# A change to a kernel

A Trainium2 kernel in raw Bass. Each change is traced through the code before it is run; then its result is given, and at the end why.

## The inputs

From the reference program:

~~~python
D_MODEL = 1024
BATCH = 1
SEQ = 1024
DEPTH = 2
DEC_BATCH = 8
DEC_SEQ = 4
PAST_LEN = 512
PAGE_SIZE = 128
MIX_W = D_MODEL
A_W = MIX_W // 2
B_W = MIX_W // 2
C_W = MIX_W // 2
ATT_W = MIX_W // 2
CHUNK = 128
A_GROUPS = A_W // CHUNK
A_GROUP_W = A_W // A_GROUPS
CONV_W = 3
POOL_WINDOWS = (2, 4, 8, 16)
C_GROUPS = len(POOL_WINDOWS)
C_GROUP_W = C_W // C_GROUPS
POOL_HIST = max(POOL_WINDOWS) - 1
HEAD_DIM = 64
N_HEADS = ATT_W // HEAD_DIM
IDX_HEADS = 8
IDX_DIM = 64
TOPK_MAX = 256
Q_BLOCK = 128
ROPE_THETA = 500000.0
D_FF = ((8 * D_MODEL // 3 + 127) // 128) * 128
N_EVEN = (DEPTH + 1) // 2
N_ODD = DEPTH // 2
ALPHA = (2.0 * DEPTH) ** 0.25
BETA = (8.0 * DEPTH) ** -0.25
LN_EPS = 1e-5
ATT_SCALE = HEAD_DIM ** -0.5
E_U = 0
E_V = E_U + A_W
E_B = E_V + A_W
E_C = E_B + B_W
E_H = E_C + B_W
EVEN_COLS = E_H + B_W
O_P = 0
O_Q = O_P + C_W
O_K = O_Q + ATT_W
O_V = O_K + ATT_W
O_QI = O_V + ATT_W
O_KI = O_QI + IDX_HEADS * IDX_DIM
O_WI = O_KI + IDX_DIM
~~~

The reference program's inputs, by name, type and shape:

~~~text
x_prompt: float32 [1, 1024, 1024]
x_sample: float32 [8, 4, 1024]
state_b_conv: float32 [1, 8, 2, 512]
state_c_pool: float32 [1, 8, 15, 512]
cache_k: float32 [1, 40, 128, 8, 64]
cache_v: float32 [1, 40, 128, 8, 64]
cache_kidx: float32 [1, 40, 128, 64]
state_ffn_conv: float32 [2, 8, 2, 5632]
page_table: int32 [8, 4]
w_in_even: float32 [1, 1024, 2560]
a_ln_g: float32 [1, 512]
a_ln_b: float32 [1, 512]
a_ws: float32 [1, 4, 128, 128]
a_bs: float32 [1, 4, 128]
b_conv_w: float32 [1, 3, 512]
w_out_even: float32 [1, 1024, 1024]
w_in_odd: float32 [1, 1024, 2632]
c_w: float32 [1, 4, 128, 128]
c_scale: float32 [1, 512]
w_out_odd: float32 [1, 1024, 1024]
ln_mix_g: float32 [2, 1024]
ln_mix_b: float32 [2, 1024]
ffn_w_up: float32 [2, 1024, 5632]
ffn_conv_w: float32 [2, 3, 5632]
ffn_conv_b: float32 [2, 5632]
ffn_w_down: float32 [2, 2816, 1024]
ln_ffn_g: float32 [2, 1024]
ln_ffn_b: float32 [2, 1024]
~~~

## The kernel

This version passes the check below. Parts that the changes do not touch are left out, as marked.

~~~python
from contextlib import ExitStack
import concourse.bass as bass
from concourse import mybir
ALU = mybir.AluOpType
ACT = mybir.ActivationFunctionType
AXX = mybir.AxisListType.X
F32 = mybir.dt.float32
F32R = mybir.dt.float32r
BF16 = mybir.dt.bfloat16
I32 = mybir.dt.int32
U32 = mybir.dt.uint32
U16 = mybir.dt.uint16
I8 = mybir.dt.int8
P = 128
NP = 1024
SEQS, DEC = 8, 4
NS = SEQS * DEC
NT = NP + NS
# ... lines 19 to 22 left out
HEADS, HD = 8, 64
# ... lines 24 to 43 left out
GA, GB = 0, 1
HALF = 512
WID = (HALF, NT - HALF)
# ... lines 47 to 58 left out
F1A = I1B + 22
# ... lines 60 to 92 left out
S_DOTS, S_FIRST = 4, 20
# ... lines 94 to 122 left out
def dots_at(n, end):
# ... lines 124 to 129 left out
    if I1B + 19 <= n < F1A + DOTS67:
        return [24 + 2 * (n - I1B - 19)]
    if F1A + DOTS67 <= n < F1A + DOTS67 + 8:
        return [32 + 2 * (n - F1A - DOTS67)]
    return []
QUAD = SEQS // 2
def sample_at(n):
    a = n - F1A - S_FIRST
    return ([g for g in range(2) if a == (QUAD + 2, 2 * SEQS - QUAD - 1)[g]], [a - SEQS] if SEQS <= a < 2 * SEQS else [],
            [a] if 0 <= a < SEQS else [], [g for g in range(2) if a == QUAD * g + QUAD - 1])
def kept_at(n):
    a = n - F1A - S_FIRST
# ... lines 142 to 147 left out
FAR = -1.0e30
def build(nc, io):
    with ExitStack() as ctx:
        def sem(name):
            return ctx.enter_context(nc.semaphore(name))
# ... lines 153 to 160 left out
        def fixed(name, shape, dt):
            t = at(name, shape, dt, top[0])
            top[0] += size(shape, dt)
            return t
# ... lines 165 to 171 left out
        XH = fixed("XH", [P, KD, NT], F32R)
        xl_off = top[0]
        XL = fixed("XL", [P, KD, NT], F32R)
        XLF = at("XLF", [P, KD, NT], F32, xl_off)
        z_off = top[0]
        Z = fixed("Z", [P, KD, NT], F32)
        ring = top[0]
        top[0] += 3 * 8192
        RAW = [at(f"RAW{s}", [P, KD, P], F32, ring + 8192 * s) for s in range(3)]
        WL = [at(f"WL{s}", [P, KD, P], F32R, ring + 8192 * s) for s in range(3)]
        WH = [at(f"WH{s}", [P, KD, P], F32R, ring + 8192 * s + 4096) for s in range(3)]
        ident = fixed("ident", [P, P], F32)
        onesd = fixed("onesd", [P, P], F32)
        lnp = fixed("lnp", [P, 4, 2, KD], F32)
        epst = fixed("epst", [P, 1], F32)
        seed = fixed("seed", [P, 7], F32)
        ptab = fixed("ptab", [1, SEQS * PAGES], I32)
        stats = fixed("stats", [P, 3, 8], F32)
        wtok = fixed("wtok", [P, 9, HEADS], F32)
        G = top[0]
        END = nc.sbuf_usable_end
        ROW = NT * 4
        def piece(base, m):
            return base + m * ROW + HALF * 4
# ... lines 196 to 220 left out
        (HH0, HL0), h_end = region(H, ("HH0", [P, NB, WID[1]], F32R), ("HL0", [P, NB, WID[1]], F32R))
# ... lines 222 to 225 left out
        (fpar0, fhist, fst, carry0, hfB), fend = region(
            h_end, ("fpar0", [P, 2 * FC, 4], F32), ("fhist", [P, 2 * FC, SEQS, 2], F32), ("fst", [P, 2 * FC, 18], F32),
            ("carry0", [P, 2 * FC, 2], F32), ("hfB", [P, WID[1]], F32))
        (peA0, peA1, peA2, RQ0, RQ1, cw0, icnt, RCA, RSA, qfA0, qfA1, shA, wiA), e = region(
            H, *[(f"peA{j}", [P, PEXG[0]], F32) for j in range(3)], ("RQ0", [P, 4 * P], F32), ("RQ1", [P, 4 * P], F32),
            ("cw0", [P, 4, P], F32), ("icnt", [P, 4, 16], F32), ("RCA", [P, HALF], F32), ("RSA", [P, HALF], F32),
            ("qfA0", [P, HALF], F32), ("qfA1", [P, HALF], F32), ("shA", [P, HALF], F32), ("wiA", [HEADS, HALF], F32))
# ... lines 233 to 242 left out
        (QB_, QIB_), T0 = region(H, ("QB_", [P, 4, WID[1]], F32), ("QIB_", [P, 4, WID[1]], F32))
# ... lines 244 to 246 left out
        (RCB, RSB, qfB0, qfB1, shB, phist, pst, peB2), e = region(
            r0_off + 2 * NP * 4, ("RCB", [P, WID[1]], F32), ("RSB", [P, WID[1]], F32), ("qfB0", [P, WID[1]], F32),
            ("qfB1", [P, WID[1]], F32), ("shB", [P, WID[1]], F32), ("phist", [P, 4, SEQS, PH], F32), ("pst", [P, 4, 9, PH], F32),
# ... lines 250 to 276 left out
        (QIs, hsum, cmask, wrow), e = region(
            piece(x_off, 4), ("QIs", [P, SEQS, NS], F32), ("hsum", [P, 2, NS], F32), ("cmask", [NS, NS], F32),
            ("wrow", [P, 2], F32))
# ... lines 280 to 298 left out
        QBs = [at(f"QBs{c}", [P, SEQS * NS], F32, piece(z_off, 5 + c // 2) + c % 2 * SEQS * NS * 4) for c in range(4)]
# ... lines 300 to 322 left out
        def products(t):
            return (R if t >= 16 else RQ)[t % 2][:, 0:P * (3 + t // 8)]
# ... lines 325 to 368 left out
        wis = nc.dram_tensor("wi_rows", (SEQS, HEADS, DEC), F32, kind="Internal").ap()
        xb_rows = nc.dram_tensor("xb_rows", (P, KD, WID[1]), F32, kind="Internal").ap()
        pooled_rows = nc.dram_tensor("pooled_rows", (P, 4, WID[1]), F32, kind="Internal").ap()
# ... lines 372 to 378 left out
        turned, turn_evac = sem("turned"), sem("turned_emptied")
# ... lines 380 to 394 left out
        rope_in, l1_in, cw_in, phist_in, phist_set, pwin, pooled, pst_set, pst_out = (
            sem(n) for n in ("rope_tables_in", "l1_params_in", "c_weights_in", "pool_history_in", "pool_history_set",
                             "pool_window", "pooled", "pool_state_set", "pool_state_written"))
        za_set, xb_set, zb_in, pooled_in = (
            sem(n) for n in ("residual_a_set", "residual_b_set", "residual_b_in", "pooled_b_in"))
        xb_out = [sem("residual_b_out0"), sem("residual_b_out1")]
        pooled_out = [sem("pooled_b_out0"), sem("pooled_b_out1")]
        sv_kept, sv_turned = sem("sa_values_kept"), sem("sa_values_turned")
        weighted = sem("i_weighted")
        pool_zero = sem("pool_edge_cleared")
        shuf, shufs, rcos, roped = (sem(n) for n in ("rope_partner", "rope_sine", "rope_cosine", "rope_done"))
        cmm, c_hi, cevac = sem("c_multiplied"), sem("c_high"), sem("c_rest")
        wi_out, wi_in = sem("wi_rows_out"), sem("wi_rows_in")
        sconst_in, rep_in, qib_zero, qib_set, pt_in = (
            sem(n) for n in ("sample_consts_in", "sample_rows_in", "qib_cleared", "qib_set", "page_table_in"))
        kix_in = sem("index_pages_in")
        sdot, srelu, ssum, ssc_set, stop_, sidx_set, sb_set = (
            sem("s_" + n) for n in ("dots", "relu", "head_sums", "scores", "top", "last", "bias"))
        dot_mm, dot_relu, sc_acc, sc_barred, top_, mb_set, mb_early = (
            sem("i_" + n) for n in ("dots", "relu", "scores", "barred", "top", "bias", "causal_bias"))
        counted, proposed, small, placed = (sem("t_" + n) for n in ("counted", "proposed", "settled", "places"))
        page_in = [sem("pages_in0"), sem("pages_in1")]
        qb_zero, qb_set = sem("qb_cleared"), sem("qb_set")
# ... lines 418 to 430 left out
        def parts(row, hist=0):
            return [row[:, hist:hist + 2 * TW].rearrange("p (c t) -> p c t", c=2),
                    row[:, hist + 2 * TW:hist + NP],
                    sample_cols(row, hist, hist + DEC, DEC, NP)]
# ... lines 435 to 438 left out
        def group_parts(row, gr, hist):
            if gr == GA:
                return [row[:, hist:hist + HALF]]
            return [row[:, hist:hist + BC], row[:, hist + BC:hist + HALF], sample_cols(row, hist, hist + DEC, DEC)]
# ... lines 443 to 452 left out
        def ffn_place(pz):
            if pz == 2:
                return (extA0, extA1), (cvA0, cvA1), hfA, lambda q: HHA[q][:, :], lambda q: HLA[q][:, :]
            w = WID[pz % 2]
# ... lines 457 to 466 left out
        def _(sp):
# ... lines 468 to 478 left out
            for dst, name in ((lng[:, :], "lng"), (lnb[:, :], "lnb"), (wsT[:, :, :], "wsT"), (bd[:, :, :], "bd"),
                              (bsb[:, :, :], "bsb"), (bw[:, :, :], "bw"), (bh[:, :, :, :], "bh"), (lnp[:, :, :, :], "lnp")):
                sp.dma_start(dst, io[name]).then_inc(mix_in, 16)
# ... lines 482 to 498 left out
            for n in range(3, STEPS):
                load_slab(n)
                if I1B + 16 <= n < I1B + 22:
                    if n == I1B + 16:
                        sp.wait_ge(pt_in, 16)
# ... lines 504 to 524 left out
        def _(pe):
# ... lines 526 to 551 left out
            def turn(row, f):
                pe.wait_ge(consts_in, 16)
                for part in range(3):
                    pe.wait_ge(turn_evac, f + part + 1)
# ... lines 556 to 618 left out
            def weights_turn(gr):
# ... lines 620 to 624 left out
                pe.wait_ge(turn_evac, f + 2)
# ... lines 626 to 629 left out
            def values_turn_a(v):
                wait_emptied(pe, I1[0] + I_V + v)
                pe.wait_ge(turn_evac, max(27, 26 + v))
# ... lines 633 to 635 left out
            def values_turn_b(v):
# ... lines 637 to 639 left out
                pe.wait_ge(dot_relu, 24)
                if v >= 2:
                    pe.wait_ge(turn_evac, f)
# ... lines 643 to 645 left out
                pe.transpose(PS[0:NS, bank + 1, 0:P], row[:, HALF:WID[1]], ident[:, :]).then_inc(turned, 1)
            def sample_dots(s):
                o = PS[32 * (s % 4):32 * (s % 4) + 32, :, :]
                pe.matmul(o[:, 1, :], QIs[:, s, :], kix[s][:, :], start=True, stop=True)
                pe.matmul(o[:, 3, 0:NS], QIs[:, s, :], KI[:, NP:NT], start=True, stop=True).then_inc(sdot, 1)
            def sample_sums():
                pe.wait_ge(sconst_in, 48)
# ... lines 653 to 658 left out
            def dots(t):
                b = 2 + t // 8
                n = P * (b + 1)
                pe.wait_ge(dot_relu, t)
                if t == 0:
                    pe.wait_ge(roped, 7)
                if t == 16:
                    pe.wait_ge(roped, 20)
                    pe.wait_ge(ln_d, KD * 5)
                    pe.wait_ge(turn_evac, 32)
                if t == 24:
                    pe.wait_ge(turn_evac, 40)
                q0 = (b % 4) * P
                for a in range(0, n, 512):
                    w = min(512, n - a)
                    for j in range(2):
                        half = slice(64 * j, 64 * j + 64)
# ... lines 676 to 679 left out
            def sample_logits(s):
                g, x = s // QUAD, s % QUAD
                if s == 0:
                    pe.wait_ge(qb_set, 8)
                    pe.wait_ge(sb_set, 2)
                    pe.wait_ge(rep_in, 16 * SEQS)
# ... lines 686 to 725 left out
            def logits(es):
# ... lines 727 to 739 left out
                for a in range(0, n, 512):
                    w = min(512, n - a)
                    for x in es:
                        half, c = slice(64 * (x % 2), 64 * (x % 2) + 64), x % 8 // 2
# ... lines 744 to 790 left out
            def beside(n, end):
# ... lines 792 to 804 left out
                if (n, end) == (F1A + S_DOTS, 1):
                    pe.wait_ge(qib_set, 8)
# ... lines 807 to 847 left out
            def mixed(f):
                g, part = f // 3 - 4, f % 3
                pe.wait_ge(turn_evac, f + 1)
# ... lines 851 to 890 left out
        def _(act):
            for k in range(0, KD, 2):
                act.dma_start(Z[:, k, :], io["xT"][:, k, :]).then_inc(x_in[k], 16)
            def split_high(n):
                if n < STEPS:
                    kc = DEPTH_OF[n]
                    act.wait_ge(loaded[n % 3], 16 * (n // 3 + 1))
                    act.activation(WH[n % 3][:, 0:kc, :], RAW[n % 3][:, 0:kc, :], ACT.Copy).then_inc(w_hi, 1)
            split_high(0)
            for k in range(KD):
                act.wait_ge(x_in[k], 16)
                act.activation(XH[:, k, :], Z[:, k, :], ACT.Copy).then_inc(x_hi, 1)
            split_high(1)
            act.dma_start(ident[:, :], io["ident"]).then_inc(consts_in, 16)
            act.dma_start(ptab[:, :], io["ptab"]).then_inc(pt_in, 16)
# ... lines 906 to 923 left out
            def mix_high(g):
                act.wait_ge(gate_f, g + 1)
                act.activation(MH[:, g, :], mf[:, :], ACT.Copy).then_inc(mix_hi, 1)
            for jj in range(4):
# ... lines 928 to 938 left out
                act.activation(MH[:, 4 + jj, :], cf[:, :], ACT.Copy).then_inc(gated_hi, 1)
# ... lines 940 to 957 left out
            def norm_mean(q):
# ... lines 959 to 961 left out
                act.activation(by_bank(LNS[q][3][:, :], gr), wide(gr, norm_banks(q)[0]), ACT.Copy).then_inc(ln_a, 1)
# ... lines 963 to 967 left out
            def norm_out(q, m):
# ... lines 969 to 972 left out
                if q in NORM_FINAL:
                    act.activation(z, z, ACT.Identity, scale=gain, bias=shift).then_inc(ln_z, 1)
# ... lines 975 to 977 left out
                else:
                    act.activation(XLF[:, m, COL[gr]], z, ACT.Identity, scale=gain, bias=shift)
                    act.activation(XH[:, m, COL[gr]], z, ACT.Identity, scale=gain, bias=shift).then_inc(x_hi, 1)
            def hidden_high(pz, q, c):
# ... lines 982 to 985 left out
                act.activation(hh(q), hf[:, 0:WID[pz % 2]], ACT.Copy).then_inc(h_hi, 1)
            def ffn(pz, q_norm, blocks):
# ... lines 988 to 995 left out
                if pz == 2:
                    act.wait_ge(roped, 28)
# ... lines 998 to 1001 left out
                for n, nb, c0 in blocks:
                    if n == F0C:
                        act.wait_ge(cmm, 4)
                        act.wait_ge(roped, 15)
                        act.wait_ge(turned, 29)
                        act.wait_ge(sc_acc, 16)
                        act.wait_ge(pooled, 4)
                        act.wait_ge(pst_set, 4)
                    for q in range(nb):
                        c = c0 + q
                        for j in range(2):
# ... lines 1013 to 1016 left out
                            if s >= F1A + DOTS67:
# ... lines 1018 to 1023 left out
                            for dst, src_ in zip(group_parts(ext[j], gr, HIST), slot_parts(s)):
                                ins = act.activation(dst, src_, ACT.Copy)
                            if gr == GA:
                                act.wait_ge(hmul, FC * pz + c)
                                ins = act.activation(cv[j][:, 0:HALF], slot(s), ACT.Identity,
                                                     scale=fpar[:, 2 * c + j, 2:3], bias=fpar[:, 2 * c + j, 3:4])
# ... lines 1030 to 1032 left out
                            if j == 1:
                                act.wait_ge(conv_done, u + 2)
                                w = EXTG[gr] - HIST
                                if pz == 2 and c >= GATE_TANH:
                                    act.wait_ge(h_lo, FC * pz + c)
                                    act.activation(hfA[:, :], cv[0][:, 0:HALF], ACT.Tanh, scale=0.5).then_inc(silu_done, 1)
# ... lines 1039 to 1043 left out
                    for m in range(KD):
                        beside(n + m, 0)
                        ahead(n + m)
                        if n + m >= F1A + DOTS67:
# ... lines 1048 to 1050 left out
                        if c0 + nb == FC:
                            square(q_norm, m)
                        beside(n + m, 1)
                    if gr == GB and c0 + nb == FC:
                        act.wait_ge(st_done, 2 * FC * (pz + 1) + 2)
                        act.dma_start(io["o_fst"][layer], fst[:, :, :]).then_inc(fst_out, 16)
            def rectified(t):
                act.wait_ge(dot_mm, t + 1)
                if t == 0:
                    act.wait_ge(turn_evac, 27)
                if t == 16:
                    act.wait_ge(turn_evac, 32)
                    act.wait_ge(fst_out, 16)
                if t >= 2:
                    act.wait_ge(sc_acc, t - 1)
                act.activation(products(t), dots_of(t), ACT.Relu).then_inc(dot_relu, 1)
                act.wait_ge(dot_relu, t + 1)
                act.activation(products(t), products(t), ACT.Copy,
                               scale=wtok[:, 2 + t // 8, t % 8:t % 8 + 1]).then_inc(weighted, 1)
            def signs_of(k):
                if k == 0:
                    act.wait_ge(sc_barred, 6)
                    act.wait_ge(sdot, SEQS)
                else:
                    act.wait_ge(proposed, k)
                for x, b in enumerate((6, 7)):
                    out, total = signs[x][:, 0:P * (b + 1)], tk[:, CNT, x:x + 1]
                    if k == 0:
                        ins = act.activation(out, SC[b], ACT.Sign, accum_out=total)
                    elif k < 32:
                        ins = act.activation(out, SC[b], ACT.Sign, scale=tk[:, SG, x:x + 1], bias=tk[:, CAND, x:x + 1],
# ... lines 1082 to 1092 left out
            def sample_norm(g):
                act.wait_ge(ssump, g + 1)
                act.activation(sp_[:, :], sp_[:, :], ACT.Copy, scale=prc[:, g:g + 1]).then_inc(snorm, 1)
            def sample_turned(g):
# ... lines 1097 to 1099 left out
                act.activation(spt[:, :, :], PS[:, 3, :].rearrange("p (t r) -> p t r", t=4), ACT.Copy).then_inc(ste, 1)
                act.activation(sptn[:, :], PS[0:NS, 7 - 2 * g, P:2 * P], ACT.Copy).then_inc(ste, 1)
            def sample_kept(g):
# ... lines 1103 to 1105 left out
                act.activation(kept[:, :], sample_bank(g), ACT.Copy).then_inc(sv_kept, 1)
            def sample_out(g):
                act.wait_ge(sv_turned, g + 1)
                for h in range(HEADS):
                    half, c = slice(64 * (h % 2), 64 * (h % 2) + 64), h // 2
                    act.activation(atts[half, c, 16 * g:16 * g + 16].rearrange("p (s q) -> p s q", s=4),
                                   sample_bank(g)[half, 0:P].rearrange("p (s r) -> p s r", s=4)[:, :, DEC * h:DEC * h + DEC],
                                   ACT.Copy).then_inc(satt, 1)
            def exp(e):
# ... lines 1115 to 1118 left out
                if e == 33:
                    act.wait_ge(sc_acc, 48)
                if e >= 2:
                    act.wait_ge(atp, e - 1)
                act.activation(probs(e), logits_of(e), ACT.Exp, scale=-1.0, bias=nmx[:, j:j + 1], accum_out=psm[:, j:j + 1]).then_inc(aexp, 1)
            def norm_probs(e):
                act.wait_ge(asum, e + 1)
                act.activation(probs(e), probs(e), ACT.Copy, scale=prc[:, e % 2:e % 2 + 1]).then_inc(anorm, 1)
            def turned_probs(e):
# ... lines 1128 to 1133 left out
                dst = turned_probs_of(e)
# ... lines 1135 to 1138 left out
            def attended(e):
# ... lines 1140 to 1143 left out
                act.activation(XH[:, 4 + c, b * P:(b + 1) * P], attended_bank(e // 2), ACT.Copy).then_inc(ao_hi, 1)
            def c_kept(g, gr):
# ... lines 1146 to 1149 left out
                act.activation(by_bank(XH[:, g, COL[gr]], gr), wide(gr, bank), ACT.Copy, scale=csc[:, g:g + 1]).then_inc(c_hi, 1)
            def beside(n, end):
# ... lines 1152 to 1167 left out
                if end:
# ... lines 1169 to 1171 left out
                    done, back = kept_at(n)
# ... lines 1173 to 1188 left out
                if n == F1A + S_FIRST + 18 and end:
                    act.wait_ge(satt, 16)
                    for c in range(4):
                        act.activation(XH[:, 4 + c, NP:NT], atts[:, c, :], ACT.Copy).then_inc(ao_hi, 1)
# ... lines 1193 to 1197 left out
                if n == F1A + 55 and end:
# ... lines 1199 to 1201 left out
                    act.dma_start(Z[:, :, COL[GB]], xb_rows).then_inc(zb_in, 16)
# ... lines 1203 to 1206 left out
            def copied(n, i, scale=1.0):
                gr = GROUP_OF[n]
                act.wait_ge(mm_done, n + 1)
                act.activation(by_bank(qf[gr][i % 2][:, 0:WID[gr]], gr), slot(n), ACT.Copy, scale=scale).then_inc(evac_done[n % 2], 1)
# ... lines 1211 to 1213 left out
            def in1(gr):
                for i in range(22):
# ... lines 1216 to 1218 left out
                    if i == 1:
                        act.wait_ge(mm_done, n + 1)
                        act.activation(by_bank(wiT[gr][:, :], gr), slot(n, HEADS), ACT.Copy).then_inc(evac_done[n % 2], 1)
                        if gr == GB:
                            wait_emptied(act, n)
                            act.dma_start(wis.rearrange("s h q -> h s q"),
                                          wiB[:, HALF:WID[GB]].rearrange("p (s q) -> p s q", s=SEQS)).then_inc(wi_out, 16)
                    elif i < I_V:
                        if gr == GB and i == 0:
                            act.wait_ge(ln_d, KD * 4)
                        if i:
                            act.wait_ge(roped, 13 * gr + max(i, 3))
                        copied(n, i, HD ** -0.5 if i >= I_Q else 1.0)
                    elif i < I_P:
                        v = i - I_V
                        if v < 2:
                            act.wait_ge(roped, 13 * gr + i)
# ... lines 1236 to 1250 left out
                    if gr == GB:
                        if i == 3:
                            act.dma_start(io["o_k"][:, :, 0:HALF], K[:, :, 0:HALF]).then_inc(kv_out, 16)
                            act.wait_ge(turn_evac, 31)
# ... lines 1255 to 1286 left out
            for g in range(2):
                for x in range(QUAD):
                    act.dma_start(rep[:, g, :].rearrange("p (c s r) -> p c s r", c=4, s=QUAD)[:, :, x, :],
                                  io["rep"][:, QUAD * g + x, :].rearrange("p (c r) -> p c r", c=4)).then_inc(rep_in, 16)
# ... lines 1291 to 1294 left out
            tables(GB)
            in1(GB)
            act.wait_ge(mm_done, F1A)
            act.dma_start(iota[:, :], io["iota"]).then_inc(sconst_in, 16)
            act.dma_start(cmask[:, :], io["cmask"]).then_inc(sconst_in, 16)
            act.dma_start(hsum[:, :, :], io["hsum"]).then_inc(sconst_in, 16)
# ... lines 1301 to 1304 left out
            for g in range(4):
                c_kept(g, GB)
# ... lines 1307 to 1323 left out
        def _(pool):
            def split_rest(n):
                if n < STEPS:
                    kc = DEPTH_OF[n]
                    pool.wait_ge(w_hi, n + 1)
                    for k in range(0, kc, LOW_PIECE):
                        rows = slice(k, k + LOW_PIECE)
                        pool.tensor_tensor(WL[n % 3][:, rows, :], RAW[n % 3][:, rows, :], WH[n % 3][:, rows, :].bitcast(F32),
                                           ALU.subtract).then_inc(w_lo, 1)
            pool.memset(onesd[:, :], 1.0 / D)
            pool.memset(epst[:, :], EPS)
            pool.memset(bext[:, 0:HIST], 0.0).then_inc(bstd, 1)
            split_rest(0)
            split_rest(1)
            split_rest(2)
            pool.wait_ge(mix_in, 128)
            pool.affine_select(out=wsT[:, :, :], in_=wsT[:, :, :], pattern=[[0, 4], [1, P]], compare_op=ALU.is_ge,
                               fill=0.0, base=0, channel_multiplier=-1).then_inc(masked, 1)
            pool.affine_select(out=bd[:, :, :], in_=bd[:, :, :], pattern=[[0, 4], [1, NS]], compare_op=ALU.is_ge,
                               fill=0.0, base=0, channel_multiplier=-1).then_inc(masked, 1)
            for n in range(3, 12):
                split_rest(n)
            for jj in range(4):
                n = 8 + 3 * jj
                pool.wait_ge(bconv, jj + 1)
                pool.tensor_copy(sample_cols(bext, HIST, HIST + DEC, HIST + DEC, NP)[:, :, 0:HIST],
# ... lines 1350 to 1355 left out
                pool.tensor_copy(bst[:, jj, 2:18].rearrange("p (s q) -> p s q", s=SEQS),
                                 sample_cols(bext, HIST, HIST + DEC, 2, NP)).then_inc(bstd, 1)
# ... lines 1358 to 1364 left out
                    pool.wait_ge(ln_a, q + 1)
                    pool.wait_ge(sq_done, KD * (q + 1))
                    pool.wait_ge(zs_done, 7 * (q + 1))
                z = zrow(m, gr)
                pool.tensor_tensor(z, z, LNS[q][3][:, :], ALU.subtract).then_inc(ln_sub, 1)
            def score(t):
                b, h = 2 + t // 8, t % 8
                sc, r_ = SC[b], products(t)
                pool.wait_ge(weighted, t + 1)
                if t == 16:
                    pool.wait_ge(ln_sub, KD * 5)
                    pool.wait_ge(ln_rb, 5)
                if h == 0:
                    pool.tensor_copy(sc, r_).then_inc(sc_acc, 1)
                else:
                    pool.wait_ge(sc_acc, t)
                    pool.tensor_tensor(sc, sc, r_, ALU.add).then_inc(sc_acc, 1)
                if h == 7:
                    pool.wait_ge(sc_acc, t + 1)
                    diag = sc[:, b * P:(b + 1) * P]
                    pool.affine_select(out=diag, in_=diag, pattern=[[-1, P]], compare_op=ALU.is_ge,
                                       fill=BARRED, base=0, channel_multiplier=1).then_inc(sc_barred, 1)
            def beside(n, end):
                if (n, end) == (F1A + S_DOTS + 3, 0):
                    pool.wait_ge(sdot, SEQS)
                    for c in range(4):
                        pool.memset(QBs[c][:, :], 0.0).then_inc(qb_zero, 1)
                    pool.iota(place16[:, :], [[-1, NP]], base=NP, channel_multiplier=0,
                              allow_small_or_imprecise_dtypes=True).then_inc(placed, 1)
                if end:
                    for t in dots_at(n, 0):
# ... lines 1396 to 1405 left out
            def ffn(pz, blocks):
# ... lines 1407 to 1409 left out
                if gr == GA:
                    if pz == 0:
                        pool.wait_ge(mm_done, F0A)
                    else:
                        pool.wait_ge(roped, 28)
# ... lines 1415 to 1422 left out
                for n, nb, c0 in blocks:
                    for x in range(2 * nb):
# ... lines 1425 to 1429 left out
                        if gr == GB:
# ... lines 1431 to 1434 left out
                            pool.tensor_copy(sample_cols(ext[j], HIST, HIST + DEC, HIST + DEC)[:, :, 0:HIST],
# ... lines 1436 to 1439 left out
                        else:
                            pool.tensor_copy(fst[:, local, 0:2], ext[j][:, HALF:HALF + HIST])
                            pool.tensor_copy(fst[:, local, 2:18].rearrange("p (s q) -> p s q", s=SEQS),
                                             sample_cols(ext[j], HIST, HIST + DEC, 2)).then_inc(st_done, 1)
# ... lines 1444 to 1448 left out
            def in1(gr):
                for i in range(22):
# ... lines 1451 to 1453 left out
                    if gr == GA and i == 5:
                        pool.memset(MB01[:, :], 0.0).then_inc(mb_early, 1)
                        pool.wait_ge(mb_early, 1)
                        for a in (0, 2 * P):
                            ins = pool.affine_select(out=MB01[:, a:a + P], in_=MB01[:, a:a + P], pattern=[[-1, P]],
                                                     compare_op=ALU.is_ge, fill=FAR, base=0, channel_multiplier=1)
                        ins.then_inc(mb_early, 1)
                    if gr == GA and 9 <= i < 9 + KD:
                        m = i - 9
                        pool.tensor_tensor(zrow(m, GA), XH[:, m, COL[GA]].bitcast(F32), XL[:, m, COL[GA]].bitcast(F32),
                                           ALU.add).then_inc(za_set, 1)
                    if gr == GB and 3 <= i < 3 + KD:
# ... lines 1466 to 1470 left out
                        pool.tensor_tensor(spill[m % 2][:, :], XH[:, m, COL[GB]].bitcast(F32), XL[:, m, COL[GB]].bitcast(F32),
                                           ALU.add).then_inc(xb_set, 1)
                    if i >= I_P:
# ... lines 1474 to 1481 left out
                        if gr == GB:
# ... lines 1483 to 1487 left out
                            pool.tensor_copy(sample_cols(row, PH, PH + DEC, PH + DEC)[:, :, 0:PH],
# ... lines 1489 to 1492 left out
                        else:
                            pool.wait_ge(phist_set, g + 1)
                            pool.tensor_copy(pst[:, g, 0, :], row[:, HALF:HALF + PH])
                            pool.tensor_copy(pst[:, g, 1:9, :], sample_cols(row, PH, PH + DEC, PH)).then_inc(pst_set, 1)
                    beside(n, 1)
            projection(O0[0])
            projection(O0[1])
            ffn(0, ffn_blocks(0))
            ffn(1, ffn_blocks(1)[0:1])
            in1(GA)
            ffn(1, ffn_blocks(1)[1:])
            projection(O1A)
            in1(GB)
            pool.wait_ge(mm_done, F1A)
            pool.memset(QIs[:, :, :], 0.0).then_inc(qib_zero, 1)
            ffn(2, ffn_blocks(2))
            projection(O1B)
            for m in range(KD):
                norm_centred(6, m)
            ffn(3, ffn_blocks(3))
            for m in range(KD):
                norm_centred(7, m)
        @block.vector
        def _(dve):
# ... lines 1517 to 1520 left out
            dve.memset(seed[:, 4:5], 0.0).then_inc(turn_evac, 2)
            dve.memset(seed[:, 5:6], 0.0).then_inc(roped, 2)
# ... lines 1523 to 1526 left out
            for v in range(4):
                cols = slice(v * P, (v + 1) * P)
                for part in range(3):
                    f = 3 * v + part
                    dve.wait_ge(turned, f + 1)
                    if part < 2:
                        dve.tensor_copy(vtok[:, 4 * part:4 * part + 4, cols],
                                        turn_bank(f).rearrange("p (b c) -> p b c", b=4)).then_inc(turn_evac, 1)
                    else:
                        dve.tensor_copy(vtoks[:, cols], turn_bank(f)[0:NS, 0:P]).then_inc(turn_evac, 1)
            dve.wait_ge(turn_evac, 14)
# ... lines 1538 to 1558 left out
            for t in range(9):
                a, w = vblock(t)
                dve.wait_ge(vln, 11 + t + 1)
                dve.tensor_tensor(a, a, lnb[0:w, :], ALU.add).then_inc(vnorm, 1)
# ... lines 1563 to 1565 left out
            def mixed(f):
# ... lines 1567 to 1570 left out
                if part < 2:
                    o = mf[:, part * 512:(part + 1) * 512].rearrange("p (b t) -> p b t", b=4)
                    dve.tensor_tensor(o, turn_bank(f).rearrange("p (b t) -> p b t", b=4),
                                      bsb[:, g, None, :].to_broadcast([P, 4, P]), ALU.add).then_inc(turn_evac, 1)
                    return
                o = mf[:, NP:NT].rearrange("p (s q) -> p s q", s=SEQS)
                dve.tensor_tensor(o, turn_bank(f)[:, 0:NS].rearrange("p (s q) -> p s q", s=SEQS),
                                  bsb[:, g, None, 0:DEC].to_broadcast([P, SEQS, DEC]), ALU.add).then_inc(turn_evac, 1)
                dve.wait_ge(turn_evac, 2 + f + 1)
# ... lines 1580 to 1587 left out
            def first_tap(row, out, w, taps_w, tap_sem, value):
                if len(taps_w) == 4:
                    dve.tensor_scalar(out, row[:, 2:2 + w], taps_w[2], taps_w[3], ALU.mult, ALU.add).then_inc(tap_sem, 1)
# ... lines 1591 to 1593 left out
            def other_taps(row, out, w, taps_w, tap_sem, value, done):
                dve.scalar_tensor_tensor(out, row[:, 0:w], taps_w[0], out, ALU.mult, ALU.add).then_inc(tap_sem, 1)
                dve.wait_ge(tap_sem, value)
                dve.scalar_tensor_tensor(out, row[:, 1:1 + w], taps_w[1], out, ALU.mult, ALU.add).then_inc(done, 1)
# ... lines 1598 to 1625 left out
            def projected(n, m, pre, scaled):
                gr = GROUP_OF[n]
                z = zrow(m, gr)
                if pre:
                    inputs[0] += 1
                    dve.tensor_tensor(z, XH[:, m, COL[gr]].bitcast(F32), XL[:, m, COL[gr]].bitcast(F32), ALU.add).then_inc(z_pre, 1)
                    dve.wait_ge(z_pre, inputs[0])
                dve.wait_ge(mm_done, n + 1)
                if scaled:
                    dve.scalar_tensor_tensor(by_bank(z, gr), by_bank(z, gr), ALPHA, slot(n), ALU.mult,
                                             ALU.add).then_inc(evac_done[n % 2], 1)
                else:
                    dve.tensor_tensor(by_bank(z, gr), by_bank(z, gr), slot(n), ALU.add).then_inc(evac_done[n % 2], 1)
            def summed(q, m):
# ... lines 1640 to 1642 left out
                if m == 1:
                    dve.tensor_tensor(zs[:, :], zrow(0, gr), zrow(1, gr), ALU.add).then_inc(zs_done, 1)
                if m >= 2:
                    dve.wait_ge(zs_done, 7 * q + m - 1)
                    dve.tensor_tensor(zs[:, :], zs[:, :], zrow(m, gr), ALU.add).then_inc(zs_done, 1)
                for x in ([m - 1] if m >= 2 else []) + ([m] if m == KD - 1 else []):
# ... lines 1649 to 1651 left out
                    dve.tensor_tensor(zq[:, :], zq[:, :], sq[x % 2][:, :], ALU.add).then_inc(zq_done, 1)
# ... lines 1653 to 1689 left out
            def hidden_rest(pz, q, c):
                hf, hh, hl = ffn_place(pz)[2:5]
                dve.wait_ge(h_hi, FC * pz + c + 1)
                if pz == 1 and c == BLOCKS[0]:
                    dve.wait_ge(roped, 15)
                    dve.wait_ge(turned, 29)
                    dve.wait_ge(pooled, 4)
                if pz == 2 and q == 4:
                    dve.wait_ge(sc_acc, 48)
                dve.tensor_tensor(hl(q), hf[:, 0:WID[pz % 2]], hh(q).bitcast(F32), ALU.subtract).then_inc(h_lo, 1)
            def hidden(pz, c):
                cv, hf = ffn_place(pz)[1:3]
                if pz == 2 and c >= GATE_TANH:
# ... lines 1703 to 1707 left out
                    dve.scalar_tensor_tensor(hf[:, :], hf[:, :], 1.0, cv[1][:, 0:HALF], ALU.add, ALU.mult).then_inc(hmul, 1)
# ... lines 1709 to 1761 left out
            def rotate(gr, i, dst):
# ... lines 1763 to 1765 left out
                dve.wait_ge(roped, r + 2)
                wait_emptied(dve, I1[gr] + i)
                dve.tensor_tensor(dst, x, RC[gr][:, :], ALU.mult).then_inc(rcos, 1)
# ... lines 1769 to 1773 left out
                dve.tensor_tensor(dst, dst, shuffled[:, :], ALU.add).then_inc(roped, 1)
            windows = [0]
            def pool_windows(gr, g):
# ... lines 1777 to 1787 left out
                while reach < w:
                    o = bufs[0]
                    lo = 2 * reach - 1
                    dve.tensor_tensor(o[:, lo:width], a[:, lo:width], a[:, lo - reach:width - reach], ALU.add).then_inc(pwin, 1)
# ... lines 1792 to 1794 left out
                if gr == GA:
                    dst = pooledA[g]
                    dve.scalar_tensor_tensor(dst[:, 16:HALF], a[:, PH + 16:PH + HALF], 1.0 / w, row[:, PH + 16:PH + HALF],
# ... lines 1798 to 1801 left out
                    dve.tensor_tensor(dst[:, 0:16], a[:, PH:PH + 16], row[:, PH:PH + 16], ALU.subtract).then_inc(pooled, 1)
                else:
                    dst = pooledS[g % 2]
                    dve.scalar_tensor_tensor(dst[:, HALF:WID[GB]].rearrange("p (s q) -> p s q", s=SEQS),
                                             sample_cols(a, PH, PH + DEC, DEC), 1.0 / w, sample_cols(row, PH, PH + DEC, DEC),
                                             ALU.mult, ALU.subtract)
                    dve.scalar_tensor_tensor(dst[:, 0:HALF], a[:, PH:PH + HALF], 1.0 / w, row[:, PH:PH + HALF],
# ... lines 1809 to 1824 left out
            def weights_kept(gr):
                f, bank = (24, 4) if gr == GA else (29, 7)
                dve.wait_ge(turned, f + 1)
                dve.tensor_copy(wtok[:, 4 * gr:4 * gr + 4, :],
                                PS[:, bank, 0:4 * HEADS].rearrange("p (t h) -> p t h", t=4)).then_inc(turn_evac, 1)
            def values_kept_a(v):
                dve.wait_ge(turned, 26 + v)
                dve.tensor_copy(VT[:, 0:4, v * P:(v + 1) * P],
                                PS[:, 4 + v % 2, :].rearrange("p (b c) -> p b c", b=4)).then_inc(turn_evac, 1)
            def values_kept_b(v):
                cols, bank = slice(v * P, (v + 1) * P), 4 + 2 * (v % 2)
                dve.wait_ge(turned, 32 + 2 * v)
                if v == 0:
                    dve.wait_ge(wi_out, 16)
                dve.tensor_copy(VT[:, 4:8, cols], PS[:, bank, :].rearrange("p (b c) -> p b c", b=4)).then_inc(turn_evac, 1)
                dve.tensor_copy(VS[:, cols], PS[0:NS, bank + 1, 0:P]).then_inc(turn_evac, 1)
            def blocked(dst, src, cleared, count, done):
                dve.wait_ge(cleared, count)
                for h in range(HEADS):
                    half = slice(64 * (h % 2), 64 * (h % 2) + 64)
                    dve.tensor_copy(dst(half, h), src[half, h // 2, HALF:WID[GB]].rearrange("p (s q) -> p s q", s=SEQS)).then_inc(done, 1)
            def sample_relu(g):
                dve.wait_ge(wi_in, 32)
                dve.wait_ge(sdot, 4 * (g + 1))
                dve.tensor_scalar(rab[g][:, 0:PAST], PS[:, 1, :], 0.0, wrow[:, g:g + 1], ALU.max, ALU.mult)
                dve.tensor_scalar(rab[g][:, PAST:SK], PS[:, 3, 0:NS], 0.0, wrow[:, g:g + 1], ALU.max, ALU.mult).then_inc(srelu, 1)
            def sample_scores():
                dve.wait_ge(ssum, 1)
                dve.wait_ge(sconst_in, 48)
                dve.tensor_copy(ssc[:, 0:PAST], PS[0:NS, 1, :]).then_inc(ssc_set, 1)
                dve.tensor_tensor(ssc[:, PAST:SK], PS[0:NS, 3, 0:NS], cmask[:, :], ALU.add).then_inc(ssc_set, 1)
# ... lines 1856 to 1898 left out
            def threshold(k):
# ... lines 1900 to 1912 left out
                if k == 0:
                    dve.tensor_tensor(both(TA), both(CNT), both(KK0), ALU.is_ge).then_inc(small, 1)
                    settled()
                    dve.tensor_scalar(both(SG), both(TA), 2.0, -1.0, ALU.mult, ALU.add).then_inc(small, 1)
# ... lines 1917 to 1919 left out
                elif bits:
                    dve.tensor_tensor(raw(HIT), both(CNT), both(KK), ALU.is_ge).then_inc(small, 1)
# ... lines 1922 to 1927 left out
                    elif FIRST_KEY <= k < MASKED - 1:
                        dve.tensor_scalar(both(CAND), both(SO), -(2.0 ** (MASKED - 2 - k)), None, ALU.add).then_inc(small, 1)
                        settled()
                elif k == 32:
                    dve.tensor_scalar(both(TAU), both(SO), -1.0, None, ALU.mult).then_inc(small, 1)
                    settled()
                    dve.scalar_tensor_tensor(both(TAU), both(TAU), TINY, both(TAU), ALU.is_ge, ALU.mult).then_inc(small, 1)
# ... lines 1935 to 1942 left out
                elif k == 33:
# ... lines 1944 to 1948 left out
                    dve.scalar_tensor_tensor(both(TB), both(TAU), NEXT, both(TAU), ALU.mult, ALU.add).then_inc(small, 1)
# ... lines 1950 to 1958 left out
                elif k == 34:
                    dve.wait_ge(placed, 1)
                    dve.scalar_tensor_tensor(both(KK), both(ABOVE), -2.0, both(KK0), ALU.mult, ALU.add).then_inc(small, 1)
# ... lines 1962 to 1971 left out
                else:
                    dve.tensor_scalar(both(TA), both(SO), -1.0, 0.5, ALU.mult, ALU.add).then_inc(small, 1)
# ... lines 1974 to 1988 left out
            def row_max(e):
# ... lines 1990 to 1996 left out
                dve.tensor_tensor_reduce(logits_of(e), logits_of(e), bias_of(b), -1.0, -BARRED, ALU.add, ALU.min,
# ... lines 1998 to 2014 left out
            def beside(n, end):
# ... lines 2016 to 2021 left out
                    for g in range(4):
                        c_rest(g, GA)
                if (n, end) == (I1B + 10, 1):
                    weights_kept(GB)
                if end:
                    for v in value_row_at(n):
                        values_kept_b(v)
                if (n, end) == (F1A + 1, 0):
                    dve.wait_ge(roped, 28)
                    blocked(lambda half, h: QIs[half, :, DEC * h:DEC * h + DEC], QIB_, qib_zero, 1, qib_set)
                if (n, end) == (F1A + S_DOTS + 1, 0):
                    sample_relu(0)
                if (n, end) == (F1A + S_DOTS + 2, 0):
                    sample_relu(1)
                if (n, end) == (F1A + S_DOTS + 3, 0):
                    sample_scores()
                if (n, end) == (F1A + S_DOTS + 4, 0):
                    blocked(lambda half, h: QBs[h // 2][half, :].rearrange("p (s r) -> p s r", s=SEQS)[
                        :, :, DEC * (h % 2):DEC * (h % 2) + DEC], QB_, qb_zero, 4, qb_set)
                for u in range(S_ROUNDS.get(n, 0) if end else 0):
                    sample_round(rounds[0])
                    rounds[0] += 1
                if (n, end) == (F1A + S_FIRST - 1, 0):
                    sample_bias()
                _, now, _, taken_now, _, _, _, _, out = units_at(n, end)
                if out:
# ... lines 2048 to 2052 left out
                if end:
# ... lines 2054 to 2064 left out
                    if n == F1A + S_FIRST + 18:
# ... lines 2066 to 2082 left out
            in1(GB)
            ffn(2, 5, ffn_blocks(2))
            for g in range(4):
                c_rest(g, GB)
# ... lines 2087 to 2116 left out
        for base in (1536, 2048, 1024):
# ... lines 2118 to 2212 left out
~~~

## The check

Each version is built for the chip and then run in the instruction-level simulator with its race detector on. The run must end, and the outputs must be finite and agree with the reference within bounds. A version can fail by a data race, a semaphore race, a deadlock, NaN or inf, wrong values, a read of memory that it has not written, or a refusal by the build. The simulator fills memory that was never written with NaN and refuses most reads of bytes that still belong to an earlier tile. The race detector takes semaphore waits and drains, with what follows from them, as order. Queue order serves between TensorE's matmuls and transposes, except in the row-tile case below; on another engine it does not order a compute instruction's write after an earlier compute instruction's read, whatever the distance. It also counts as data races, when nothing orders them, two engines on one PSUM bank and 32-partition quadrant, reads included; two matmuls from different row tiles of one tiling mode into one bank and quadrant; and two Pool instructions in which different Q7 cores both read or both write the same 16 partitions, the cores being counted from each operand's start partition. A wait on an engine's compute instruction covers its earlier compute instructions. Most reads of SBUF or PSUM bytes last written under another tensor's name are refused, padding included.

## Change 1, to the kernel above

~~~diff
--- before.py
+++ after.py
@@ -400,7 +400,6 @@
         xb_out = [sem("residual_b_out0"), sem("residual_b_out1")]
         pooled_out = [sem("pooled_b_out0"), sem("pooled_b_out1")]
         sv_kept, sv_turned = sem("sa_values_kept"), sem("sa_values_turned")
-        weighted = sem("i_weighted")
         pool_zero = sem("pool_edge_cleared")
         shuf, shufs, rcos, roped = (sem(n) for n in ("rope_partner", "rope_sine", "rope_cosine", "rope_done"))
         cmm, c_hi, cevac = sem("c_multiplied"), sem("c_high"), sem("c_rest")
@@ -1056,17 +1055,11 @@
                         act.dma_start(io["o_fst"][layer], fst[:, :, :]).then_inc(fst_out, 16)
             def rectified(t):
                 act.wait_ge(dot_mm, t + 1)
-                if t == 0:
-                    act.wait_ge(turn_evac, 27)
                 if t == 16:
-                    act.wait_ge(turn_evac, 32)
                     act.wait_ge(fst_out, 16)
                 if t >= 2:
                     act.wait_ge(sc_acc, t - 1)
                 act.activation(products(t), dots_of(t), ACT.Relu).then_inc(dot_relu, 1)
-                act.wait_ge(dot_relu, t + 1)
-                act.activation(products(t), products(t), ACT.Copy,
-                               scale=wtok[:, 2 + t // 8, t % 8:t % 8 + 1]).then_inc(weighted, 1)
             def signs_of(k):
                 if k == 0:
                     act.wait_ge(sc_barred, 6)
@@ -1370,15 +1363,19 @@
             def score(t):
                 b, h = 2 + t // 8, t % 8
                 sc, r_ = SC[b], products(t)
-                pool.wait_ge(weighted, t + 1)
+                weight = wtok[:, b, h:h + 1]
+                pool.wait_ge(dot_relu, t + 1)
+                if t == 0:
+                    pool.wait_ge(turn_evac, 27)
                 if t == 16:
+                    pool.wait_ge(turn_evac, 32)
                     pool.wait_ge(ln_sub, KD * 5)
                     pool.wait_ge(ln_rb, 5)
                 if h == 0:
-                    pool.tensor_copy(sc, r_).then_inc(sc_acc, 1)
+                    pool.tensor_scalar(sc, r_, weight, None, ALU.mult).then_inc(sc_acc, 1)
                 else:
                     pool.wait_ge(sc_acc, t)
-                    pool.tensor_tensor(sc, sc, r_, ALU.add).then_inc(sc_acc, 1)
+                    pool.scalar_tensor_tensor(sc, r_, weight, sc, ALU.mult, ALU.add).then_inc(sc_acc, 1)
                 if h == 7:
                     pool.wait_ge(sc_acc, t + 1)
                     diag = sc[:, b * P:(b + 1) * P]
~~~

### Trace

1. Hunks in order.
 - Hunk 1 removes the semaphore `weighted`.
 - Hunk 2, in `rectified(t)` on ScalarE, removes the waits on `turn_evac` 27 (t = 0) and 32 (t = 16), the wait on its own `dot_relu`, and the Copy that scaled `products(t)` by `wtok`.
 - Hunk 3, in `score(t)` on Pool, waits on `dot_relu` and `turn_evac` instead of `weighted`. It turns `tensor_copy` into `tensor_scalar` and `tensor_tensor` into `scalar_tensor_tensor`, each with a [P, 1] column of `wtok`.

2. The semaphore. The printed uses of `weighted` are its declaration, one increment and one wait. All three go. No printed line still names it, so no undefined name and no unmet wait is visible.

3. Weight index. The old scale was `wtok[:, 2 + t // 8, t % 8:t % 8 + 1]`; the new one is `wtok[:, b, h:h + 1]` with `b, h = 2 + t // 8, t % 8`.
 - t = 0 gives (2, 0), t = 15 gives (3, 7), t = 16 gives (4, 0), and t = 47 gives (7, 7).
 - The columns match on every trip.

4. Is `wtok` written before Pool reads it? `weights_kept(GA)` writes blocks 0 to 3.
 - `turn_evac` starts at 2 from the seed, the vtok copies add 12, and the mixed rows add 12, giving 26. The copy of f = 24 brings 27.
 - Pool waits for 27 at t = 0, which covers blocks 2 and 3.
 - Four `values_kept_a` copies bring 31, and `weights_kept(GB)` brings 32. Pool waits for that at t = 16, which covers blocks 4 to 7.
 - The GB write touches different blocks from those read at t < 16, so a late Pool read does not meet it. The bytes are ordered and carry the same name.

5. Does Pool read a product too soon? The Relu now makes the final contents of `products(t)` and raises `dot_relu` to t + 1, and Pool waits for `dot_relu` t + 1.
 - At t = 0 that is 1, at t = 23 it is 24, and at t = 47 it is 48.
 - The ScalarE self-wait protected only the removed in-place Copy.

6. Is a product slot overwritten while Pool reads it? `RQ` and `R` each alternate by t % 2.
 - The Relu at t = 2 waits for `sc_acc` 1, raised by score(0), the last reader of slot 0.
 - At t = 47 it waits for 46, raised by score(45). Since score(t) is now the reader that raises `sc_acc`, the reuse is ordered.

7. The accumulation. For h > 0 Pool waits for `sc_acc` t, so the previous write of `sc` has completed before the in-place read.
 - For t = 1 the wait is 1; for t = 47 it is 47.
 - `affine_select` then waits for t + 1. Every operand spans all 128 partitions from partition 0, so the Q7 cores keep their own 16 partitions.
 - The arithmetic is (r · weight) + sc, the same sum as before up to rounding.

8. Does the removed `turn_evac` 32 wait leave a hole at t = 16? `dots(16)` on TensorE still waits for `turn_evac` 32, and the Relu waits for `dot_mm` 17, which follows it. The order survives through TensorE.

9. Does the removed `turn_evac` 27 wait leave one at t = 0? Formerly `dots(2)`, through `dot_relu` 2, also inherited it, which could have kept the dots off bank 4 while VectorE copies the weights out.
 - The printed guard is `pe.wait_ge(roped, 7)`, meeting the fourth query rotation after the two seed increments and the key rotation.
 - VectorE's wait value covers its earlier instructions, but the place of `weights_kept(GA)` and the GA dots' banks are left out. The suspicion stays possible but unsupported by a printed line.

10. Legality of the new Pool instructions. All operands (`sc`, `products(t)`, `wtok`) are SBUF and F32, so the ban on GpSimd touching PSUM does not bite.
 - `tensor_scalar` has one tensor input and a [P, 1] scalar, an ordinary elementwise form.
 - `scalar_tensor_tensor` needs two tensor streams and a per-partition pointer scalar in one instruction. Every printed use of it before the change is on VectorE: `other_taps`, `projected`, `hidden`, `pool_windows`, `threshold`.
 - Pool's printed work is `memset`, `iota`, `affine_select`, `tensor_copy` and `tensor_tensor`. No printed line shows Pool taking a pointer scalar at all.

11. Does the Trainium skill settle that? Its GPSIMD page names `tensor_tensor`, `tensor_copy`, `memset`, `iota` and reductions, and describes a microcode dispatcher that looks up the opcode. The Trainium skill does not say whether the fused three-operand form has a Pool entry. On VectorE the form is a program of the ALU slices, which is no evidence that the Q7 cores carry it. If it is refused, that falls in score(1), already when the kernel is built, ahead of any schedule.

12. Weighing. Ordering, indices, slot reuse and arithmetic close on printed waits. The riskiest new access in the data flow is Pool's read of `wtok`, closed by `pool.wait_ge(turn_evac, 27)` and `pool.wait_ge(turn_evac, 32)`. The bank question of step 9 is only possible. The open point is `pool.scalar_tensor_tensor`, a VectorE form moved to an engine where no printed line uses it. A refusal would be certain on every schedule and met first. The forecast leans to a refusal by the build, with a pass as the main alternative.

Verdict before the run: the build refuses it (chance of passing: 36 in 100).

### Result

The version was refused by the build.

~~~text
ValueError: I-26384: Engine Pool is invalid for TensorScalarPtr instruction. Must be DVE. A scalar_tensor_tensor runs only on the Vector engine (DVE), and the compiler refuses the program. Use nc.vector.scalar_tensor_tensor
  line 1499, in _: in1(GA)
  line 1494, in in1: beside(n, 1)
  line 1394, in beside: score(t + 1)
  line 1378, in score: pool.scalar_tensor_tensor(sc, r_, weight, sc, ALU.mult, ALU.add).then_inc(sc_acc, 1)
~~~

## Trying a fix

Steps 10 and 11 found it: the message names `pool.scalar_tensor_tensor` at line 1378, reached through `score(t + 1)` at line 1394, as DVE-only. Pool must multiply and add separately, with a completion wait between; this leaves ScalarE relieved of the scaling.

~~~diff
--- before.py
+++ after.py
@@ -401,4 +401,5 @@
         pooled_out = [sem("pooled_b_out0"), sem("pooled_b_out1")]
         sv_kept, sv_turned = sem("sa_values_kept"), sem("sa_values_turned")
+        weighted = sem("i_weighted")
         pool_zero = sem("pool_edge_cleared")
         shuf, shufs, rcos, roped = (sem(n) for n in ("rope_partner", "rope_sine", "rope_cosine", "rope_done"))
@@ -1376,5 +1377,7 @@
                 else:
                     pool.wait_ge(sc_acc, t)
-                    pool.scalar_tensor_tensor(sc, r_, weight, sc, ALU.mult, ALU.add).then_inc(sc_acc, 1)
+                    pool.tensor_scalar(r_, r_, weight, None, ALU.mult).then_inc(weighted, 1)
+                    pool.wait_ge(weighted, t - t // 8)
+                    pool.tensor_tensor(sc, sc, r_, ALU.add).then_inc(sc_acc, 1)
                 if h == 7:
                     pool.wait_ge(sc_acc, t + 1)
~~~

`score(0)` built its `tensor_scalar` before the refusal, so the split form should build. Only h > 0 raises `weighted`: t = 1 waits for 1, t = 9 for 8 and t = 47 for 42, all matching. The add still raises `sc_acc`, so slot reuse stays ordered. The remaining risk is step 9's bank question, hidden until now by the refusal and resting on left-out lines; a pass is more likely. Chance of passing: 82 in 100.

The patched version passed the check.

The patch cures the fault: the build accepts both Pool instructions, and the check passes with the added wait; the patched version was not run on a chip. ScalarE stays free of the scaling Copy. Given up is the fused form, so Pool writes the product back and reads it again for h above 0. The call of `score(0)` stands in left-out lines, but `pool.wait_ge(sc_acc, t)` needs `score(0)` ahead of `score(1)` in Pool's queue, and the patched version shows that the `tensor_scalar` builds.

## Why change 1 failed

The rule comes from the refusal's own text: on this target the fused scale-and-add form belongs to the Vector engine, so Pool cannot hold it on any schedule. Before the change the lines were protected by the division of the work: ScalarE scaled the product with its Copy, and Pool was left with `tensor_copy` and a two-input `tensor_tensor`.

A per-partition scalar on Pool is not what was refused: the patched version has Pool's `tensor_scalar` with `weight` as its scalar, and it passes.

The trace in hindsight. The forecast was right. Step 10 decided it, by noting that every earlier printed `scalar_tensor_tensor` is on VectorE; step 11 placed the refusal at `score(1)`, which fits the message. The counts 26, 27, 31 and 32 for `turn_evac` agree with the printed increments and waits, though the calls of `mixed` and `values_kept_a` are left out.

Step 10 is wrong that the form needs a per-partition pointer scalar: `projected` gives it the constant `ALPHA`. Its wider doubt about Pool "taking a pointer scalar at all" is settled by the patched version, where `pool.tensor_scalar` takes one. Step 11 left the refusal conditional, for want of a rule.

Step 9's bank question and step 7's claim about `SC` rest on left-out lines. The patched version leaves out ScalarE's two waits on `turn_evac` and passes, so the check found no race in the order that step 9 doubted.

To carry over. When a change moves arithmetic to another engine, check each instruction form for that engine: here Pool takes `tensor_scalar` with a per-partition scalar and `tensor_tensor`, but not `scalar_tensor_tensor`, which is for the Vector engine alone.
